# A change to a kernel

A Trainium2 kernel in raw Bass. Each change is traced through the code before it is run; then its result is given, and at the end why.

## The inputs

From the reference program:

~~~python
D_MODEL = 1024
BATCH = 1
SEQ = 256
DEPTH = 2
CTX_LEN = 256
GRID_W = 64
FN_GROUPS = 4
FN_GROUP_DIM = 128
FN_WIDTH = FN_GROUPS * FN_GROUP_DIM
DA_HEADS = 4
DA_HEAD_DIM = 64
DA_V_DIM = 2 * DA_HEAD_DIM
DA_QK_WIDTH = DA_HEADS * 2 * DA_HEAD_DIM
DA_V_WIDTH = DA_HEADS * DA_V_DIM
DA_Q_BLOCK = 128
NA_HEADS = 8
NA_HEAD_DIM = 64
NA_WIDTH = NA_HEADS * NA_HEAD_DIM
NA_ROWS = 8
NA_COLS = 16
NA_Q_BLOCK_W = 16
NA_K_BLOCK_W = 32
ROPE_THETA = 10000.0
ROPE_AXIS_DIM = DA_HEAD_DIM // 2
N_BRANCH = 3
PROJ_SPLITS = (
    FN_WIDTH,
    FN_WIDTH + DA_QK_WIDTH,
    FN_WIDTH + 2 * DA_QK_WIDTH,
    FN_WIDTH + 2 * DA_QK_WIDTH + DA_V_WIDTH,
    FN_WIDTH + 2 * DA_QK_WIDTH + DA_V_WIDTH + NA_WIDTH,
    FN_WIDTH + 2 * DA_QK_WIDTH + DA_V_WIDTH + 2 * NA_WIDTH,
    FN_WIDTH + 2 * DA_QK_WIDTH + DA_V_WIDTH + 3 * NA_WIDTH,
)
PROJ_WIDTH = PROJ_SPLITS[-1] + N_BRANCH * D_MODEL
D_FF = 2816
CONV_W = 3
N_MOD = 6
NORM_EPS = 1e-6
SUBLN_EPS = 1e-5
NEG_INF = -1e30
def setup_inputs(seed=0):
    out = dict(first_inputs(seed))
    for name, value in second_inputs(seed + 1).items():
        if name != "x":
            out[name + "_2"] = value
    return out
def setup_inputs(seed=0):
    import zlib
    import numpy as np
    out = dict(_drawn_inputs(seed))
    spreads = {}
    factors = {'g_mix': 8.0,
     'g_ffn': 5.57,
     'b_gate': 8.0,
     'lam': 3.034,
     'subln_g': 8.0,
     'rpb': 8.0,
     'conv_b': 5.706,
     'ffn1_norm_2': 4.843,
     'mix_norm_2': 3.89,
     'ffn2_norm_2': 6.025,
     'kv_norm_2': 8.0,
     'nsa_k_norm_2': 8.0,
     'cmp_pos_k_2': 8.0,
     'cmp_pos_v_2': 24.592,
     'nsa_q_norm_2': 8.0}
    for name, (base, spread) in spreads.items():
        noise = np.random.default_rng([zlib.crc32(name.encode()), seed]).standard_normal(out[name].shape)
        drawn = base * np.exp(spread * noise) if base else spread * noise
        out[name] = __import__('jax').numpy.asarray(drawn.astype(out[name].dtype))
    for name, factor in factors.items():
        out[name] = (out[name] * factor).astype(out[name].dtype)
    return out
~~~

## The kernel

This version passes the check below. Parts that the changes do not touch are left out, as marked.

~~~python
import itertools
import math
import numpy as np
import concourse.bass as bass
from concourse import mybir
from contextlib import ExitStack
F32 = mybir.dt.float32
F32R = mybir.dt.float32r
# ... lines 9 to 18 stand in the diff
    _SMALL += [(f"b_ada{_l}", 48), (f"g_mix{_l}", 8), (f"g_ffn{_l}", 8), (f"b_gate{_l}", 24),
               (f"subln_g{_l}", 1), (f"conv_w{_l}", 132), (f"conv_b{_l}", 44), (f"lam{_l}", 4),
               (f"ffn1_norm{_l}", 8), (f"mix_norm{_l}", 8), (f"ffn2_norm{_l}", 8)]
# ... lines 22 to 28 left out
_CC = [("ident", 128), ("ones", 128), ("bones", 128)]
# ... lines 30 to 32 left out
def _offsets(items, base=0):
# ... lines 34 to 42 left out
class Queue:
    def __init__(self, sem):
        self.sem, self.items, self.n, self.seen = sem, [], 0, {}
    def wait(self, tokens):
        for t in tokens:
# ... lines 48 to 53 left out
            if self.seen.get(id(sem), 0) < value:
                self.seen[id(sem)] = value
                self.items.append(("wait", sem, value))
    def __call__(self, fn, *after):
        self.wait(after)
        self.items.append(("inc", fn, self.sem, 1))
        self.n += 1
        return (self.sem, self.n)
    def quiet(self, fn, *after):
        self.wait(after)
        self.items.append(("run", fn))
# ... lines 65 to 79 left out
        self.ap, self.free = ap, []
class Slab:
    pass
def _emit(nc, mem, dram, plan):
    dry = plan is None
    plan = [] if dry else plan
    S, V, P, G, SP = (Queue(mem["sem"][n]) for n in ("act", "dve", "pe", "pool", "sp"))
    H, AH, AL, BH, BL, Y, F = (mem[n] for n in ("H", "AH", "AL", "BH", "BL", "Y", "F"))
    TMP, SQ, RS, BI, PV, CC, CX = (mem[n] for n in ("TMP", "SQ", "RS", "BI", "PV", "CC", "CX"))
    MOD, G1, G2, ST, LM, SC = (mem[n] for n in ("MOD", "G1", "G2", "ST", "LM", "SC"))
    RAWB, WH, WL, GT = mem["RAWB"], mem["WH"], mem["WL"], mem["GT"]
    act, dve, pe = nc.scalar, nc.vector, nc.tensor
    stt = dve.scalar_tensor_tensor
    def mark(name):
        MARKS.append((name, sum(x[0] != 'wait' for x in P.items)))
# ... lines 95 to 97 left out
    def cc(name):
        a, b = OC[name]
        return CC[:, a:b]
# ... lines 101 to 106 stand in the diff
        sem = mem["side"][side_n[0]]
        side_n[0] += 1
        G.wait(after)
        G.items.append(("inc", lambda: nc.gpsimd.dma_start(dst, src), sem, 16))
        return (sem, 16)
# ... lines 112 to 117 stand in the diff
        bank_n[0] += 1
        b.was, b.free = b.free, None
        return b
    class Ring:
        def __init__(self, aps, free=()):
            self.t = [Bank(a) for a in aps]
            for t in self.t:
# ... lines 125 to 131 stand in the diff
            self.i += 1
            b.was, b.free = b.free, None
            return b
    tmps = Ring([TMP[:, i, :] for i in range(4)])
    sqs = Ring([SQ[:, i, :] for i in range(2)])
    gts = Ring([GT[:, i, :] for i in range(2)])
    loaded, slabs = {}, {}
# ... lines 139 to 149 stand in the diff
        SP.wait([raw_free[slot]])
# ... lines 151 to 201 stand in the diff
        terms = list(terms)
        n = len(terms)
        tok = None
        P.wait(after)
        for i, (a, b, *w) in enumerate(terms):
            P.wait(w)
            f = (lambda a=a, b=b, i=i: pe.matmul(out, a, b, start=start and i == 0,
                                                  stop=stop and i == n - 1))
            if i == n - 1:
                tok = P(f)
            else:
                P.quiet(f)
        return tok
    def split_terms(s, c0, xh, xl, after, k_of=lambda k: k):
        for k in range(s.kt):
            h, l = s.hi[:, k, c0:c0 + 128], s.lo[:, k, c0:c0 + 128]
            t = after[k] if isinstance(after, Each) else after
# ... lines 219 to 230 stand in the diff
    def mixed(a, b):
        gens = [a, b]
        while gens:
            for g in list(gens):
                try:
                    next(g)
                    yield
                except StopIteration:
                    gens.remove(g)
    def finish(gen):
        for _ in gen:
            pass
# ... lines 243 to 273 stand in the diff
                    yield
    def weave(main, filler, n_main, n_fill):
        owed = 0.0
        for _ in main:
            owed += n_fill / n_main
            while owed >= 1:
                owed -= 1
                next(filler, None)
        for _ in filler:
            pass
        flush()
    def split_to(dh, dl, src, *after):
        t = S(lambda: act.activation(dh, src, ACT.Copy), *after)
        return V(lambda: dve.tensor_tensor(dl, src, dh.bitcast(F32), ALU.subtract), t)
    def rstd(b, T, count, eps, t):
        t = V(lambda: dve.tensor_scalar(RS[:, 0:T], b.ap[:, 0:T], 1.0 / count, eps, ALU.mult, ALU.add), t)
        b.free = [t]
        t = V(lambda: dve.reciprocal(RS[:, 0:T], RS[:, 0:T]), t)
        return S(lambda: act.activation(RS[:, 0:T], RS[:, 0:T], ACT.Sqrt), t)
    class Norm:
        def __init__(self, T, at_once=False):
# ... lines 295 to 321 left out
        def split(self, segs, last_use, a0=0):
            self.sum()
            ready = Each()
            for k in range(8):
                m = tmps.take()
                for c0, c1, gain, shift in segs:
                    tv = V(_stt_norm(stt, m.ap[:, c0:c1], H, RS, k, c0, c1, gain), self.tr, m.was)
# ... lines 329 to 337 left out
                ready.append(tl)
            return ready
    t_pv = side_load(PV[:, :], dram["small"])
    t_cc = side_load(CC[:, :], dram["consts"])
    t_x = [side_load(H[:, :, 0:256], dram["xT"]), side_load(H[:, :, 256:512], dram["ctxT"])]
    t_c1 = side_load(CX[:, 0:NC1], dram["consts1"])
# ... lines 344 to 346 left out
    for i, n in enumerate(("c", "c_ctx")):
        t_sc = S(lambda i=i, n=n: act.activation(sc_v[:, :, i], sm(n), ACT.Silu))
    def ada(l, n0, n1):
# ... lines 350 to 361 stand in the diff
        bias = sm(f"b_ada{l}", n0, n)[:, :, None].to_broadcast([128, n, 2])
        t = V(lambda: dve.tensor_tensor(MOD[:, l, n0:n1, :], b.ap[:, 0:2 * n].rearrange("p (n s) -> p n s", s=2),
                                        bias, ALU.add), t)
        b.free = [t]
        for want, dst, g in ((8, G1, "g_mix"), (32, G2, "g_ffn")):
            if n0 <= want < n1:
                for s_ in range(2):
                    V(lambda want=want, dst=dst, g=g, s_=s_: stt(dst[:, l, :, s_], MOD[:, l, want:want + 8, s_], 1.0,
                                                                 sm(f"{g}{l}"), ALU.add, ALU.mult), t)
# ... lines 371 to 404 stand in the diff
    V.wait([t_cc, t_x])
    def layer(l, nrm):
        T = 512 if l == 0 else 256
        nq = T // 128
        w_in = dram["w_in"][l]
        lam_init = 0.8 - 0.6 * math.exp(-0.3 * l)
        xa = lambda k: AH[:, k, 0:T]
        xl = lambda k: AL[:, k, 0:T]
# ... lines 413 to 415 left out
        t_a = nrm.split([(0, 256, lambda k: G1[:, l, k, 0:1], mod(l, 0, 0)),
                         (256, 512, lambda k: G1[:, l, k, 1:2], mod(l, 0, 1))], P.last())
# ... lines 418 to 423 left out
        lb.free = [t]
# ... lines 425 to 511 left out
        obanks = {}
# ... lines 513 to 515 left out
        def da1(u):
            h, qt = u
            while h // 2 not in have:
                next(filler, None)
            n0 = 0 if qt < 2 else 256
            n = 512 - n0
            i = (h * nq + qt) % 2
            out = []
            for m in range(2):
                b = bank()
                r = slice(m * 64, m * 64 + 64)
                t = products(b.ap[:, 0:n], [(q_of(h)[r, qt * 128:qt * 128 + 128], k_of(h)[r, n0:512])],
                             [b.was, have[h // 2]])
                col = 4 * i + 2 * m
                t = V(lambda b=b, col=col: dve.tensor_reduce(ST[:, col:col + 1], b.ap[:, 0:n], AX.X, ALU.max, negate=True), t, S.last())
                p = tmps.take()
                t = S(lambda b=b, col=col, p=p: act.activation(p.ap[:, 0:n], b.ap[:, 0:n], ACT.Exp, bias=ST[:, col:col + 1],
# ... lines 533 to 539 stand in the diff
            def sums():
                b = bank()
                t1 = products(b.ap[:, 0:T], [(ones, q.ap[:, 0:T])], [t, b.was])
                q.free = [t1]
                def scale():
                    t2 = rstd(b, T, 128, 1e-5, [t1, V.last()])
                    m = tmps.take()
                    t3 = V(lambda: stt(m.ap[:, 0:T], q_of(h)[:, 0:T], g_sub, RS[:, 0:T], ALU.mult, ALU.mult), t2, m.was)
                    t_db[h] = split_to(BH[:, 4 + h, 0:T], BL[:, 4 + h, 0:T], m.ap[:, 0:T], t3)
                    m.free = [t_db[h]]
                put_off.append(scale)
            put_off.append(sums)
        def da2(u, st):
            h, qt = u
            n, ((p0, t0), (p1, t1)) = st
            c = 4 * ((h * nq + qt) % 2)
            t = V(lambda: dve.reciprocal(ST[:, 8 + c:12 + c], ST[:, c:c + 4]), t1)
            t = V(lambda: dve.tensor_tensor(ST[:, 8 + c:9 + c], ST[:, 11 + c:12 + c], LM[:, 0:1], ALU.mult), t, t_lam)
# ... lines 558 to 576 stand in the diff
        have = {}
        def ev_q(j):
            def ev(n, ps, t, b):
                return [S(lambda: act.activation(q_of(2 * j + n)[:, 0:T], ps, ACT.Copy, scale=0.125), t, fprev)]
# ... lines 581 to 585 left out
        def na_qk(j):
            yield from gemm(w_in, 2048 + 256 * j, 256, T, xa, xl, t_a, ev_q(j))
            yield from gemm(w_in, 2560 + 256 * j, 256, 512, fa, fl, t_a, ev_k(j))
# ... lines 589 to 593 left out
        t_nc = Each([None] * 4)
        def load_bias(h):
            dst = BI[:, (h % 2) * 512:(h % 2) * 512 + 512]
# ... lines 597 to 599 left out
        def na1(u):
            h, qt = u
# ... lines 602 to 606 left out
            b = bank()
            r = slice((h % 2) * 64, (h % 2) * 64 + 64)
            t = products(b.ap[:, 0:n], [(q_of(h // 2)[r, qt * 128:qt * 128 + 128], k_of(h // 2)[r, n0:512])],
                         [b.was, have[h // 4]])
            if qt < 2:
                bi = BI[:, (h % 2) * 512 + qt * 256:(h % 2) * 512 + qt * 256 + 256]
                t = V(lambda: dve.tensor_tensor(b.ap[:, 0:256], b.ap[:, 0:256], bi, ALU.add), t, bias_t[h])
                if qt == 1 and h + 2 < 8:
                    bi_free[h % 2] = [t]
                    load_bias(h + 2)
            col = 2 * i
            t = V(lambda: dve.tensor_reduce(ST[:, col:col + 1], b.ap[:, 0:n], AX.X, ALU.max, negate=True), t, S.last())
            p = tmps.take()
# ... lines 620 to 645 stand in the diff
        mark(f"w_out{l}")
        pdone = P.last()
        t_yh = Each(split_to(BH[:, k, 0:T], BL[:, k, 0:T], Y[:, k, 0:T], V.last(), pdone) for k in range(8))
        def residual(part):
            def ev(n, ps, t, b, hook=None):
                for s_ in range(T // 256):
                    hs = H[:, n, s_ * 256:s_ * 256 + 256]
                    g = mod(l, part, s_)(n)
                    t1 = V(lambda hs=hs, g=g, s_=s_: stt(hs, ps[:, s_ * 256:s_ * 256 + 256], g, hs, ALU.mult, ALU.add), t, V.last())
                if hook:
                    hook.add(n)
                return [t1]
# ... lines 658 to 663 left out
        t_a = nrm.split(segs[:T // 256], P.last())
        wide = Ring([F[:, i, :] for i in range(12)], [P.last(), S.last(), V.last()])
        def up_conv(tile, store):
            cw = lambda j: sm(f"conv_w{l}", j * 44 + tile, 1)
            cb = sm(f"conv_b{l}", tile, 1)
            def ev(ps, t):
                m = wide.take()
                tt = S(lambda: act.activation(m.ap[:, 0:T], ps, ACT.Identity, bias=cb, scale=cw(1)), t, m.was)
                for s_ in range(T // 256):
                    a, e = s_ * 256, s_ * 256 + 256
                    t1 = V(lambda a=a, e=e: stt(m.ap[:, a + 1:e], ps[:, a:e - 1], cw(0), m.ap[:, a + 1:e], ALU.mult, ALU.add), tt)
                    t1 = V(lambda a=a, e=e: stt(m.ap[:, a:e - 1], ps[:, a + 1:e], cw(2), m.ap[:, a:e - 1], ALU.mult, ALU.add), t1)
# ... lines 676 to 687 left out
        finish(ffn(dram["w_up"][l], dram["w_down"][l], T, xa, xl, t_a, up_conv, act_pair_conv, residual(5), nrm))
        return nrm
    def ffn(w_up, w_down, T, xa, xl, t_a, up, pair, res, hook):
        chunks = [list(range(c, min(c + 4, 22))) for c in range(0, 22, 4)]
        half_free = [P.last(), P.last()]
        ready = {}
        def do_up(ci):
            base = (ci % 2) * 4
            ready[ci] = Each()
            for a0 in range(0, len(chunks[ci]), 2):
# ... lines 698 to 710 stand in the diff
                        yield
                for j in range(2):
                    ready[ci].append(pair(base + a0 + j, store[j], store[2 + j], half_free[ci % 2]))
                yield
        def do_down(ci, hook=None):
# ... lines 716 to 729 stand in the diff
                yield
        for ci in range(len(chunks)):
            yield from do_up(ci)
            if ci:
                yield from do_down(ci - 1)
        yield from do_down(len(chunks) - 1, hook)
# ... lines 736 to 739 left out
    T = 256
    t_c2 = side_load(CX[:, 0:NC2], dram["consts2"], P.last(), V.last())
    xa = lambda k: AH[:, k, 0:T]
    xl = lambda k: AL[:, k, 0:T]
# ... lines 744 to 747 left out
    FF = F[:, :, :].rearrange("p a b -> p (a b)")
    YY = Y[:, :, :].rearrange("p a b -> p (a b)")
    def gains(name):
        return [(0, 256, lambda k: sm(name, k, 1), None)]
    def swiglu(w1, w2, t_a, nrm):
        wide = Ring([Y[:, 5 + i // 2, (i % 2) * 256:(i % 2) * 256 + 256] for i in range(6)]
                    + [H[:, i, 256:512] for i in range(4)], [P.last(), S.last(), V.last()])
        def up(tile, store):
            def ev(ps, t):
# ... lines 757 to 761 left out
                a, ta = store[tile % 2]
# ... lines 763 to 771 left out
        def res(n, ps, t, b, hook=None):
# ... lines 773 to 786 left out
    t_a = Norm(T, True).split(gains("ffn1_norm0"), P.last())
# ... lines 788 to 790 left out
    t_a = nrm.split(gains("mix_norm0"), P.last())
# ... lines 792 to 800 left out
    def ev_sv(tt, c, ps, t):
        dst = FF[:, 4096 + tt * 1024 + c:4096 + tt * 1024 + c + 256]
# ... lines 803 to 813 left out
    t_o = Each([None] * 8)
# ... lines 815 to 818 left out
    def sb1(h):
        while h // 4 not in have:
            next(sb_fill, None)
        r = slice((h % 2) * 64, (h % 2) * 64 + 64)
        q = FF[r, (h // 2) * 256:(h // 2) * 256 + 256]
        k = FF[r, 2048 + (h // 2) * 256:2048 + (h // 2) * 256 + 256]
        b = bank()
        products(b.ap[:, 0:256], [(k[:, 0:128], q)], [b.was, have[h // 4]])
        t = products(b.ap[:, 256:384], [(k[:, 128:256], q[:, 128:256])], [])
        z = b.ap[:, 0:384]
        e, ls, L = ys.take(), ys.take(), ys.take()
        t = S(lambda: act.activation(e.ap, z, ACT.Abs), t, e.was)
        t = S(lambda: act.activation(e.ap, e.ap, ACT.Exp, scale=-1.0), t)
        t = S(lambda: act.activation(e.ap, e.ap, ACT.Ln, bias=1.0), t)
        t = V(lambda: stt(ls.ap, z, 0.0, e.ap, ALU.min, ALU.subtract), t, ls.was)
        e.free = [t]
# ... lines 835 to 841 stand in the diff
        P.quiet(lambda: pe.matmul(b.ap[:, 0:256], tri, L.ap[:, 0:256], start=True, stop=False), t, b.was)
        P.quiet(lambda: pe.matmul(b.ap[:, 128:256], ones, L.ap[:, 256:384], start=False, stop=True))
        t = P(lambda: pe.matmul(b.ap[:, 256:384], tri, L.ap[:, 256:384], start=True, stop=True))
        L.free = [t]
        t = V(lambda: dve.tensor_tensor(ls.ap, b.ap[:, 0:384], ls.ap, ALU.add), t)
        b.free = [t]
        t = S(lambda: act.activation(ls.ap, ls.ap, ACT.Exp), t)
        t = V(lambda: dve.tensor_tensor(ends(ls.ap), ends(ls.ap), past2, ALU.mult), t)
        def out():
            if h % 2 == 0:
                sbo[h // 2] = bank()
            ob = sbo[h // 2]
            r = slice((h % 2) * 64, (h % 2) * 64 + 64)
            v = lambda tt: FF[:, 4096 + tt * 1024 + h * 64:4096 + tt * 1024 + h * 64 + 64]
            P.quiet(lambda: pe.matmul(ob.ap[r, 0:256], v(0), ls.ap[:, 0:256], start=True, stop=False), t, ob.was, t_v)
            t1 = P(lambda: pe.matmul(ob.ap[r, 128:256], v(1), ls.ap[:, 256:384], start=False, stop=True))
            ls.free = [t1]
            if h % 2:
# ... lines 860 to 869 stand in the diff
    mark("ffn2_0")
    t_a = nrm.split(gains("ffn2_norm0"), P.last())
    nrm = Norm(T)
    finish(swiglu(dram["f2_in"][0], dram["f2_out"][0], t_a, nrm))
    mark("kv_ffn1_1")
    t_a = nrm.split(gains("ffn1_norm1"), P.last())
    t_a2 = nrm.split(gains("kv_norm"), P.last(), a0=256)
    K2S = FF[:, 0:1024].rearrange("p (g t) -> p g t", g=4)
    K2W = FF[:, 1024:2048].rearrange("p (g t) -> p g t", g=4)
    VS = FF[:, 2048:2560].rearrange("p (a c) -> p a c", a=2)
    VW = FF[:, 2560:3072].rearrange("p (a c) -> p a c", a=2)
    KC = FF[:, 3072:3132]
    VC = FF[0:15, 3136:3392].rearrange("p (g d) -> p g d", g=4)
# ... lines 883 to 946 left out
    def kv_phase():
        A2 = slice(256, 512)
        yield from gemm(wkv, 0, 256, T, xa2, xl2, t_a2, ev_x2(0), fine=False)
        yield from gemm(wkv, 256, 256, T, xa2, xl2, t_a2, ev_x2(1), fine=False)
        t_x2 = [S.last(), V.last()]
        for i, n in enumerate(("pos_k", "pos_v")):
            bk = BK[i].rearrange("p (k g n) -> p g n k", k=16, g=4)
            pos = sm(n)
            for g in range(4):
                for half in range(2):
                    src = X2[i][:, g, half * 16:half * 16 + 240].rearrange("p (n k two) -> p n k two", n=15, k=8)[:, :, :, 0]
                    add = pos[:, None, half * 8:half * 8 + 8].to_broadcast([128, 15, 8])
                    dst = bk[:, g, :, half * 8:half * 8 + 8]
                    t_bk = V(lambda src=src, add=add, dst=dst: dve.tensor_tensor(dst, src, add, ALU.add), t_x2, fprev)
            yield
        yield from gemm_tok(wkv, 768, 256, range(2), t_a2, ev_val(VS), A=A2, fine=False)
# ... lines 963 to 974 stand in the diff
        t_hid = S.last()
        yield from gemm(wkv, 512, 256, T, xa2, xl2, t_a2, ev_key(K2S, 1), fine=False)
        kb = bank()
        t = products(kb.ap[0:64, 0:60], [(W2[0][:, j, :], HID[0][:, j, :]) for j in range(2)], [t_hid, t_w2, kb.was])
        def fin_kc(x, y, t):
            for half in range(2):
                t1 = V(lambda half=half: dve.tensor_tensor(KC[half * 64:half * 64 + 64, :], x, y, ALU.add), t, fprev)
            return [t1]
        head_norm_rope(kb.ap[0:64, 0:60], 60, sm("k_norm", 0, 1)[0:64, :], cx(O2, "cosc")[0:64, :], cx(O2, "sinc")[0:64, :],
                       cx(O2, "rot2")[0:64, 0:64], t, 64, ones[0:64, 0:64], fin_kc, kb)
        vb = bank()
        for g in range(4):
            t = products(vb.ap[0:15, g * 64:g * 64 + 64], [(HID[1][:, j, g * 15:g * 15 + 15], W2[1][:, j, :]) for j in range(2)],
                         [t_hid, t_w2, vb.was])
        vb.free = [V(lambda: dve.tensor_copy(FF[0:15, 3136:3392], vb.ap[0:15, 0:256]), t, fprev)]
        yield
        yield from gemm_tok(wkv, 1280, 256, range(2), t_a2, ev_val(VW), A=A2, fine=False)
        yield from gemm(wkv, 1024, 256, T, xa2, xl2, t_a2, ev_key(K2W, 2), fine=False)
# ... lines 993 to 996 left out
    t_a = nrm.split(gains("mix_norm1"), P.last())
    fprev = [P.last(), S.last(), V.last()]
    win = dram["nsa_in"][0]
# ... lines 1000 to 1002 left out
    def ns_q(j):
        def ev(n, ps, t, b):
            dst = FF[:, 4096 + (2 * j + n) * 256:4352 + (2 * j + n) * 256]
            def fin(x, y, t):
                return [V(lambda: dve.tensor_tensor(dst, x, y, ALU.add), t, fprev)]
            head_norm_rope(ps, 256, qn8, cx(O2, "cos2"), cx(O2, "sin2"), cx(O2, "rot2"), [t, t_q8], 128, bones, fin, b)
        yield from gemm(win, 256 * j, 256, T, xa, xl, t_a, ev)
        for _ in range(4):
            tick()
            yield
# ... lines 1013 to 1019 stand in the diff
            terms = []
            for k in range(8):
                terms += [(AH[:, k, tk], s.hi[:, k, :], t_a[k]), (AH[:, k, tk], s.lo[:, k, :]), (AL[:, k, tk], s.hi[:, k, :])]
            t = products(b.ap[:, 0:48], terms, [b.was, s.ready])
            b.free = [S(lambda tt=tt, b=b: act.activation(YY[:, tt * 48:tt * 48 + 48], b.ap[:, 0:48], ACT.Sigmoid), t, fprev)]
        done(s, t)
# ... lines 1026 to 1034 left out
    pcs = Ring([YY[:, 512 + i * 128:640 + i * 128] for i in range(4)], fprev)
    no = {}
    t_o = Each([None] * 8)
    def ns1(u):
        h, qt = u
# ... lines 1040 to 1044 left out
        nk = 128 * (qt + 1)
# ... lines 1046 to 1049 left out
        t = products(bc.ap[:, 0:15], [(q, KC[r, g * 15:g * 15 + 15])], [bc.was])
        sw = b.ap[:, 0:2 * nk].rearrange("p (a c) -> p a c", a=2)
        c = 8 * i
        ta = V(lambda: dve.tensor_tensor(sw[:, :, nk - 128:nk], sw[:, :, nk - 128:nk], caus, ALU.add), t)
        tb = V(lambda: dve.tensor_tensor(bc.ap[:, 0:15], bc.ap[:, 0:15], cx(O2, "cmask")[:, qt * 15:qt * 15 + 15], ALU.add), t)
        t = V(lambda: dve.tensor_reduce(ST[:, c + 1:c + 3], sw, AX.X, ALU.max, negate=True), ta, S.last())
        t = V(lambda: dve.tensor_reduce(ST[:, c:c + 1], bc.ap[:, 0:15], AX.X, ALU.max, negate=True), tb)
        p, pc = tmps.take(), pcs.take()
        S(lambda: act.activation(p.ap[:, 0:nk], sw[:, 0, :], ACT.Exp, bias=ST[:, c + 1:c + 2],
                                 accum_out=ST[:, c + 4:c + 5]), t, p.was)
        t = S(lambda: act.activation(p.ap[:, nk:2 * nk], sw[:, 1, :], ACT.Exp, bias=ST[:, c + 2:c + 3],
                                     accum_out=ST[:, c + 5:c + 6]))
        b.free = [t]
# ... lines 1063 to 1069 stand in the diff
        g = h // 4
        t = V(lambda: dve.reciprocal(ST[:, c + 3:c + 6], ST[:, c + 3:c + 6]), t)
        t = V(lambda: dve.tensor_tensor(ST[:, c + 3:c + 6], ST[:, c + 3:c + 6], GA[:, qt, :, h], ALU.mult), t, t_ga)
# ... lines 1073 to 1109 stand in the diff
    mark("ffn2_1")
    t_a = nrm.split(gains("ffn2_norm1"), P.last())
    finish(swiglu(dram["f2_in"][1], dram["f2_out"][1], t_a, None))
    mark("end")
    SP.wait([V.last()])
    SP.items.append(("inc", lambda: nc.sync.dma_start(dram["out"], H[:, :, 0:256]), mem["outsem"], 16))
    SP.wait([(mem["outsem"], 16)])
    return plan, dict(sync=SP, scalar=S, vector=V, tensor=P, gpsimd=G), side_n[0]
def _stt_norm(stt, dst, H, RS, k, c0, c1, gain):
    return lambda: stt(dst, H[:, k, c0:c1], gain(k), RS[:, c0:c1], ALU.mult, ALU.mult)
def _act_id(act, dst, src, bias):
# ... lines 1121 to 1133 left out
def build(nc, dram):
    ctx = ExitStack()
    with ctx:
        def sb(name, shape, dt=F32):
            return ctx.enter_context(nc.sbuf_tensor(name, shape, dt))
        def sem(name):
            return ctx.enter_context(nc.semaphore(name))
        mem = dict(H=sb("H", [128, 8, 512]), AH=sb("AH", [128, 8, 512], F32R), AL=sb("AL", [128, 8, 512], F32R),
                   BH=sb("BH", [128, 8, 512], F32R), BL=sb("BL", [128, 8, 512], F32R), Y=sb("Y", [128, 8, 512]),
                   F=sb("F", [128, 12, 512]), TMP=sb("TMP", [128, 4, 512]), SQ=sb("SQ", [128, 2, 512]), GT=sb("GT", [128, 2, 512]),
                   RS=sb("RS", [128, 512]), BI=sb("BI", [128, 1024]), PV=sb("PV", [128, NSM]),
# ... lines 1145 to 1151 stand in the diff
        mem["side"] = [sem(f"s_side{i}") for i in range(NSIDE)]
        mem["outsem"] = sem("s_out")
        plan, _, _ = _emit(nc, mem, dram, None)
        _, queues, _ = _emit(nc, mem, dram, plan)
        block = ctx.enter_context(nc.Block())
        @block.sync
        def _(eng):
            queues["sync"].play(eng)
        @block.scalar
        def _(eng):
            queues["scalar"].play(eng)
        @block.vector
        def _(eng):
            queues["vector"].play(eng)
        @block.tensor
        def _(eng):
            queues["tensor"].play(eng)
        @block.gpsimd
        def _(eng):
# ... lines 1171 to 1196 left out
    c1 = np.concatenate([cs, rot, cos, sin], 1)
    rot2 = np.zeros((128, 128))
    for base in (0, 64):
# ... lines 1200 to 1207 left out
        for base in (0, 64):
# ... lines 1209 to 1245 left out
    c0 = np.clip(qc - 8, 0, 48)
# ... lines 1247 to 1260 left out
    arrays, dram = {}, {}
    for name, v in host.items():
        arrays[f"in_{name}"] = v
        dram[name] = nc.dram_tensor(f"in_{name}", v.shape, F32, kind="ExternalInput").ap()
# ... lines 1265 to 1269 left out
~~~

## The check

Each version is built for the chip and then run in the instruction-level simulator with its race detector on. The run must end, and the outputs must be finite and agree with the reference within bounds. A version can fail by a data race, a semaphore race, a deadlock, NaN or inf, wrong values, a read of memory that it has not written, or a refusal by the build. The simulator fills memory that was never written with NaN and refuses most reads of bytes that still belong to an earlier tile. The race detector takes semaphore waits and drains, with what follows from them, as order. Queue order serves between TensorE's matmuls and transposes, except in the row-tile case below; on another engine it does not order a compute instruction's write after an earlier compute instruction's read, whatever the distance. It also counts as data races, when nothing orders them, two engines on one PSUM bank and 32-partition quadrant, reads included; two matmuls from different row tiles of one tiling mode into one bank and quadrant; and two Pool instructions in which different Q7 cores both read or both write the same 16 partitions, the cores being counted from each operand's start partition. A wait on an engine's compute instruction covers its earlier compute instructions. Most reads of SBUF or PSUM bytes last written under another tensor's name are refused, padding included.

## Change 1, to the kernel above

~~~diff
--- before.py
+++ after.py
@@ -9,10 +9,10 @@
 ALU = mybir.AluOpType
 ACT = mybir.ActivationFunctionType
 AX = mybir.AxisListType
-SPLIT, RAW = "split", "raw"
 NR = 3
-NW = 2
+NW = 4
 SLAB = 2048
+PIECE = 1024
 DFF = 2816
 _SMALL = [("c", 8), ("c_ctx", 8)]
 for _l in range(2):
@@ -101,6 +101,7 @@
     def cx(table, name):
         a, b = table[name]
         return CX[:, a:b]
+    put_off = []
     ident, ones, bones = cc("ident"), cc("ones"), cc("bones")
     side_n = [0]
     def side_load(dst, src, *after):
@@ -112,6 +113,8 @@
     banks = [Bank(b) for b in mem["banks"]]
     bank_n = [0]
     def bank():
+        while all(b.free is None for b in banks):
+            tick()
         while banks[bank_n[0] % 8].free is None:
             bank_n[0] += 1
         b = banks[bank_n[0] % 8]
@@ -125,7 +128,9 @@
                 t.free = list(free)
             self.i = 0
         def take(self):
-            assert any(t.free is not None for t in self.t), "ring held"
+            while all(t.free is None for t in self.t):
+                assert put_off, "ring held"
+                tick()
             while self.t[self.i % len(self.t)].free is None:
                 self.i += 1
             b = self.t[self.i % len(self.t)]
@@ -139,11 +144,11 @@
     raw_free = [[] for _ in range(NR)]
     w_free = [[] for _ in range(NW)]
     w_busy = [False] * NW
-    cur, w_count, split_next = [0], [0], [0]
+    cur, w_count, split_next = [0], [0], [0, 0]
     def emit_load(j):
         if j >= len(plan) or j in loaded:
             return
-        src, kt, cols, kind = plan[j]
+        src, kt, cols, cuts = plan[j]
         slot = j % NR
         dst = RAWB[:, slot, 0:kt * cols].rearrange("p (k c) -> p k c", k=kt)
         sem = mem["rawsem"][slot]
@@ -151,51 +156,53 @@
         SP.items.append(("inc", lambda: nc.sync.dma_start(dst, src), sem, 16))
         loaded[j] = (sem, 16 * (j // NR + 1))
         s = Slab()
-        s.j, s.raw, s.kt, s.cols, s.ready = j, dst, kt, cols, loaded[j]
+        s.j, s.raw, s.kt, s.cols, s.ready, s.pieces = j, dst, kt, cols, loaded[j], []
         slabs[j] = s
-    def emit_split(j):
+    def emit_split(j, i):
         s = slabs[j]
+        k0, k1, c0, c1 = plan[j][3][i]
         w = w_count[0] % NW
         w_count[0] += 1
         w_busy[w] = True
-        n = s.kt * s.cols
-        raw = RAWB[:, j % NR, 0:n]
-        hi, lo = WH[:, w, 0:n], WL[:, w, 0:n]
-        t = S(lambda: act.activation(hi, raw, ACT.Copy), s.ready, w_free[w])
-        t2 = [V(lambda: dve.tensor_tensor(lo, raw, hi.bitcast(F32), ALU.subtract), t)]
-        s.w = w
-        s.hi = hi.rearrange("p (k c) -> p k c", k=s.kt)
-        s.lo = lo.rearrange("p (k c) -> p k c", k=s.kt)
-        s.ready = t2
-        raw_free[j % NR] = t2
-        emit_load(j + NR)
-    def slab(src, kt, cols, kind=SPLIT):
+        n = (k1 - k0) * (c1 - c0)
+        raw = s.raw[:, k0:k1, c0:c1]
+        p = Slab()
+        p.w, p.kt = w, k1 - k0
+        p.hi = WH[:, w, 0:n].rearrange("p (k c) -> p k c", k=k1 - k0)
+        p.lo = WL[:, w, 0:n].rearrange("p (k c) -> p k c", k=k1 - k0)
+        t = S(lambda: act.activation(p.hi, raw, ACT.Copy), s.ready, w_free[w])
+        p.ready = V(lambda: dve.tensor_tensor(p.lo, raw, p.hi.bitcast(F32), ALU.subtract), t)
+        s.pieces.append(p)
+        if i == len(plan[j][3]) - 1:
+            raw_free[j % NR] = [p.ready]
+            emit_load(j + NR)
+    def slab(src, kt, cols, cuts=()):
         j = cur[0]
         cur[0] += 1
         if dry:
-            plan.append((src, kt, cols, kind))
+            plan.append((src, kt, cols, cuts))
             emit_load(j)
         if j == 0 and not dry:
             for i in range(NR):
                 emit_load(i)
+        return slabs[j]
+    def piece(s, i):
         while split_next[0] < len(plan):
-            k = split_next[0]
-            if plan[k][3] == RAW:
-                split_next[0] += 1
+            k, m = split_next
+            if m >= len(plan[k][3]):
+                split_next[:] = [k + 1, 0]
                 continue
             if k not in loaded or w_busy[w_count[0] % NW]:
                 break
-            emit_split(k)
-            split_next[0] += 1
-        assert split_next[0] > j or kind == RAW
-        return slabs[j]
-    def done(s, tok):
-        if plan[s.j][3] == RAW:
-            raw_free[s.j % NR] = [tok]
-            emit_load(s.j + NR)
-        else:
-            w_free[s.w] = [tok]
-            w_busy[s.w] = False
+            emit_split(k, m)
+            split_next[1] = m + 1
+        return s.pieces[i]
+    def done(p, tok):
+        w_free[p.w] = [tok]
+        w_busy[p.w] = False
+    def raw_done(s, tok):
+        raw_free[s.j % NR] = [tok]
+        emit_load(s.j + NR)
     def w_src(w, k0, kt, c0, cols):
         return w[k0 * 128:(k0 + kt) * 128, c0:c0 + cols].rearrange("(k p) c -> p k c", p=128)
     def products(out, terms, after, start=True, stop=True):
@@ -219,12 +226,12 @@
             yield h, xh(k), t
             yield h, xl(k), t
             yield l, xh(k), t
-    put_off = []
     def tick():
-        now = list(put_off)
-        put_off.clear()
-        for f in now:
-            f()
+        for _ in range(len(put_off)):
+            if put_off:
+                put_off.pop(0)()
+    def later(ticks, f):
+        put_off.append(f if ticks == 1 else lambda: later(ticks - 1, f))
     def flush():
         while put_off:
             tick()
@@ -243,31 +250,38 @@
         flush()
     def gemm(w, col0, ncols, T, xh, xl, after, evac, kt=8, k0=0, width=256, fine=True):
         for c in range(0, ncols, width):
-            s = slab(w_src(w, k0, kt, col0 + c, width), kt, width)
+            per = PIECE // (kt * 128)
+            s = slab(w_src(w, k0, kt, col0 + c, width), kt, width,
+                     [(0, kt, i * 128, (i + per) * 128) for i in range(0, width // 128, per)])
             for j in range(width // 128):
+                if j % per == 0:
+                    p = piece(s, j // per)
                 b = bank()
-                t = products(b.ap[:, 0:T], split_terms(s, j * 128, xh, xl, after), [b.was, s.ready])
-                if j == width // 128 - 1:
-                    done(s, t)
+                t = products(b.ap[:, 0:T], split_terms(p, j % per * 128, xh, xl, after), [b.was, p.ready])
+                if j % per == per - 1:
+                    done(p, t)
                 tick()
                 b.free = evac((c // 128) + j, b.ap[:, 0:T], t, b)
                 if fine or j == width // 128 - 1:
                     yield
     def gemm_tok(w, col0, ncols, tiles, after, evac, A=slice(0, 512), fine=True):
         for c in range(0, ncols, 256):
-            s = slab(w_src(w, 0, 8, col0 + c, 256), 8, 256)
+            s = slab(w_src(w, 0, 8, col0 + c, 256), 8, 256, [(0, 4, 0, 256), (4, 8, 0, 256)])
+            ps = [piece(s, 0), piece(s, 1)]
             for i, tt in enumerate(tiles):
                 b = bank()
                 def terms():
                     for k in range(8):
                         h, l = AH[:, k, A][:, tt * 128:tt * 128 + 128], AL[:, k, A][:, tt * 128:tt * 128 + 128]
-                        t = after[k]
-                        yield h, s.hi[:, k, :], t
-                        yield h, s.lo[:, k, :], t
-                        yield l, s.hi[:, k, :], t
-                t = products(b.ap[:, 0:256], terms(), [b.was, s.ready])
+                        t = [after[k], ps[k // 4].ready]
+                        wh, wl = ps[k // 4].hi[:, k % 4, :], ps[k // 4].lo[:, k % 4, :]
+                        yield h, wh, t
+                        yield h, wl, ps[k // 4].ready
+                        yield l, wh, t
+                t = products(b.ap[:, 0:256], terms(), [b.was, ps[0].ready])
                 if i == len(tiles) - 1:
-                    done(s, t)
+                    done(ps[0], t)
+                    done(ps[1], t)
                 tick()
                 b.free = evac(tt, c, b.ap[:, 0:256], t)
                 if fine or i == len(tiles) - 1:
@@ -350,12 +364,12 @@
         b = bank()
         t = None
         for c in range(n0, n1, 2):
-            s = slab(w_src(dram["w_ada"][l], 0, 8, c * 128, 256), 8, 256, RAW)
+            s = slab(w_src(dram["w_ada"][l], 0, 8, c * 128, 256), 8, 256)
             for j in range(2):
                 o = b.ap[:, 2 * (c - n0 + j):2 * (c - n0 + j) + 2]
                 t = products(o, [(s.raw[:, k, j * 128:j * 128 + 128], sc_v[:, k, :]) for k in range(8)],
                              [s.ready, t_sc, b.was])
-            done(s, t)
+            raw_done(s, t)
             if c + 2 < n1:
                 yield
         n = n1 - n0
@@ -371,34 +385,34 @@
         yield
     def mod(l, part, s_):
         return lambda k: MOD[:, l, part * 8 + k, s_:s_ + 1]
-    def attend_pv(w_ap, nk, v_of, out_ps, oinfo, t_w):
-        tb = bank()
-        for i in range(nk):
-            f = (lambda i=i: pe.transpose(tb.ap[:, i * 128:i * 128 + 128], w_ap[:, i * 128:i * 128 + 128], ident))
-            if i < nk - 1:
-                P.quiet(f, t_w, tb.was)
-            else:
-                t = P(f, t_w, tb.was)
-        pt = sqs.take()
-        t = S(lambda: act.activation(pt.ap[:, 0:nk * 128], tb.ap[:, 0:nk * 128], ACT.Copy), t, pt.was)
-        tb.free = [t]
-        t = products(out_ps, [(v_of(i), pt.ap[:, i * 128:i * 128 + 128]) for i in range(nk)], [t, oinfo])
-        pt.free = [t]
-        return t
+    def attend_pv(w, nk, v_at, out_ps, t_w, then):
+        def turn():
+            tb = bank()
+            for i in range(nk):
+                f = (lambda i=i: pe.transpose(tb.ap[:, i * 128:i * 128 + 128], w.ap[:, i * 128:i * 128 + 128], ident))
+                if i < nk - 1:
+                    P.quiet(f, t_w, tb.was)
+                else:
+                    t = P(f, t_w, tb.was)
+            w.free = [t]
+            pt = sqs.take()
+            t1 = S(lambda: act.activation(pt.ap[:, 0:nk * 128], tb.ap[:, 0:nk * 128], ACT.Copy), t, pt.was)
+            tb.free = [t1]
+            def out():
+                o, was = out_ps()
+                t2 = products(o, [(v_at(i), pt.ap[:, i * 128:i * 128 + 128]) for i in range(nk)], [t1, was])
+                pt.free = [t2]
+                then(t2)
+            later(1, out)
+        later(1, turn)
     q_of = lambda i: F[:, i, :]
     k_of = lambda i: F[:, 4 + i, :]
     v_of = lambda tt: F[:, 8 + tt, :]
-    def run_units(units, stage1, stage2):
-        prev = None
+    def run_units(units, first):
         for u in units:
             tick()
-            st = stage1(u)
-            if prev is not None:
-                stage2(*prev)
-            prev = (u, st)
+            first(u)
             yield
-        stage2(*prev)
-        yield
     mark("ada0")
     finish(ada(0, 0, 16))
     S.wait([t_cc, t_x])
@@ -533,7 +547,7 @@
                                                                accum_out=ST[:, col + 1:col + 2]), t, p.was)
                 b.free = [t]
                 out.append((p, t))
-            return n, out
+            later(1, lambda: da2(u, (n, out)))
         def subln(h):
             q = sqs.take()
             t = S(lambda: act.activation(q.ap[:, 0:T], q_of(h)[:, 0:T], ACT.Square), q.was, S.last())
@@ -558,19 +572,19 @@
             ta = V(lambda: dve.tensor_scalar(p0.ap[:, 0:n], p0.ap[:, 0:n], ST[:, 9 + c:10 + c], None, ALU.mult), t)
             t = V(lambda: stt(p0.ap[:, 0:n], p1.ap[:, 0:n], ST[:, 8 + c:9 + c], p0.ap[:, 0:n], ALU.mult, ALU.add), ta)
             p1.free = [t]
-            if qt == 0:
-                obanks[h] = bank()
-            ob = obanks[h]
             k0 = 4 - n // 128
-            t = attend_pv(p0.ap, n // 128, lambda j: F[:, 8 + k0 + j, h * 128:h * 128 + 128],
-                          ob.ap[:, qt * 128:qt * 128 + 128], ob.was, t)
-            p0.free = [t]
-            if qt == nq - 1:
-                ob.free = [S(lambda: act.activation(q_of(h)[:, 0:T], ob.ap[:, 0:T], ACT.Copy), t)]
-                subln(h)
+            def out_ps():
+                if qt == 0:
+                    obanks[h] = bank()
+                return obanks[h].ap[:, qt * 128:qt * 128 + 128], obanks[h].was
+            def then(t):
+                if qt == nq - 1:
+                    obanks[h].free = [S(lambda: act.activation(q_of(h)[:, 0:T], obanks[h].ap[:, 0:T], ACT.Copy), t)]
+                    subln(h)
+            attend_pv(p0, n // 128, lambda j: F[:, 8 + k0 + j, h * 128:h * 128 + 128], out_ps, t, then)
         mark(f"da_att{l}")
         filler = itertools.chain(da_qk(1), mixed(merge(0, "w_a", 0, t_fa), ada(0, 16, 48) if l == 0 else iter(())))
-        weave(run_units([(h, qt) for h in range(4) for qt in range(nq)], da1, da2), filler, 4 * nq,
+        weave(run_units([(h, qt) for h in range(4) for qt in range(nq)], da1), filler, 4 * nq,
               4 + 16 + (16 if l == 0 else 0))
         mark(f"na_proj{l}")
         fprev = [P.last(), S.last(), V.last()]
@@ -620,26 +634,28 @@
             t = S(lambda: act.activation(p.ap[:, 0:n], b.ap[:, 0:n], ACT.Exp, bias=ST[:, col:col + 1],
                                          accum_out=ST[:, col + 1:col + 2]), t, p.was)
             b.free = [t]
-            return n, col, p, t
+            later(1, lambda: na2(u, (n, col, p, t)))
         def na2(u, st):
             h, qt = u
             n, col, p, t = st
             t = V(lambda: dve.reciprocal(ST[:, 8 + col:9 + col], ST[:, col + 1:col + 2]), t)
             t = V(lambda: dve.tensor_scalar(p.ap[:, 0:n], p.ap[:, 0:n], ST[:, 8 + col:9 + col], None, ALU.mult), t)
-            if qt == 0 and h % 2 == 0:
-                obanks[h // 2] = bank()
-            ob = obanks[h // 2]
             k0 = 4 - n // 128
             r = slice((h % 2) * 64, (h % 2) * 64 + 64)
-            t = attend_pv(p.ap, n // 128, lambda j: F[:, 8 + k0 + j, h * 64:h * 64 + 64],
-                          ob.ap[r, qt * 128:qt * 128 + 128], ob.was, t)
-            p.free = [t]
-            if qt == nq - 1 and h % 2 == 1:
-                t_nc[h // 2] = split_to(BH[:, h // 2, 0:T], BL[:, h // 2, 0:T], ob.ap[:, 0:T], t)
-                ob.free = [t_nc[h // 2]]
+            def out_ps():
+                if qt == 0 and h % 2 == 0:
+                    obanks[h // 2] = bank()
+                ob = obanks[h // 2]
+                return ob.ap[r, qt * 128:qt * 128 + 128], ob.was
+            def then(t):
+                if qt == nq - 1 and h % 2 == 1:
+                    ob = obanks[h // 2]
+                    t_nc[h // 2] = split_to(BH[:, h // 2, 0:T], BL[:, h // 2, 0:T], ob.ap[:, 0:T], t)
+                    ob.free = [t_nc[h // 2]]
+            attend_pv(p, n // 128, lambda j: F[:, 8 + k0 + j, h * 64:h * 64 + 64], out_ps, t, then)
         mark(f"na_att{l}")
         filler = itertools.chain(na_qk(1), mixed(merge(1, "w_b", 4, t_db), ada(1, 0, 48) if l == 0 else iter(())))
-        weave(run_units([(h, qt) for h in range(8) for qt in range(nq)], na1, na2), filler, 8 * nq,
+        weave(run_units([(h, qt) for h in range(8) for qt in range(nq)], na1), filler, 8 * nq,
               4 + 16 + (24 if l == 0 else 0))
         mark(f"merge_c{l}")
         finish(merge(2, "w_c", 0, t_nc))
@@ -698,13 +714,13 @@
                 h0 = chunks[ci][a0]
                 store = []
                 for part in range(2):
-                    s = slab(w_src(w_up, 0, 8, part * DFF + h0 * 128, 256), 8, 256)
+                    s = slab(w_src(w_up, 0, 8, part * DFF + h0 * 128, 256), 8, 256, [(0, 8, 0, 128), (0, 8, 128, 256)])
                     for j in range(2):
+                        p = piece(s, j)
                         b = bank()
                         ps = b.ap[:, 0:T]
-                        t = products(ps, split_terms(s, j * 128, xa, xl, t_a), [b.was, s.ready])
-                        if j == 1:
-                            done(s, t)
+                        t = products(ps, split_terms(p, 0, xa, xl, t_a), [b.was, p.ready])
+                        done(p, t)
                         tick()
                         b.free = up(part * 22 + h0 + j, store)(ps, t)
                     if part == 0:
@@ -716,14 +732,16 @@
             base = (ci % 2) * 4
             kt = len(chunks[ci])
             for c in range(2):
-                s = slab(w_src(w_down, chunks[ci][0], kt, c * 512, 512), kt, 512)
+                s = slab(w_src(w_down, chunks[ci][0], kt, c * 512, 512), kt, 512, [(0, kt, 0, 256), (0, kt, 256, 512)])
                 for j in range(4):
+                    if j % 2 == 0:
+                        p = piece(s, j // 2)
                     b = bank()
                     ps = b.ap[:, 0:T]
-                    t = products(ps, split_terms(s, j * 128, lambda k: BH[:, base + k, 0:T],
-                                                 lambda k: BL[:, base + k, 0:T], ready[ci]), [b.was, s.ready])
-                    if j == 3:
-                        done(s, t)
+                    t = products(ps, split_terms(p, j % 2 * 128, lambda k: BH[:, base + k, 0:T],
+                                                 lambda k: BL[:, base + k, 0:T], ready[ci]), [b.was, p.ready])
+                    if j % 2:
+                        done(p, t)
                     tick()
                     b.free = res(c * 4 + j, ps, t, b, hook)
                 half_free[ci % 2] = t
@@ -835,7 +853,7 @@
         t = V(lambda: dve.tensor_tensor(L.ap, ls.ap, z, ALU.subtract), t, L.was)
         b.free = [t]
         t = V(lambda: dve.tensor_tensor(ends(L.ap), ends(L.ap), past2, ALU.mult), t, t_c2)
-        return ls, L, t
+        later(2, lambda: sb2(h, (ls, L, t)))
     def sb2(h, st):
         ls, L, t = st
         b = bank()
@@ -860,10 +878,10 @@
                 i = h // 2
                 t_o[i] = split_to(BH[:, i, 0:T], BL[:, i, 0:T], ob.ap[:, 0:T], t1)
                 ob.free = [t_o[i]]
-        put_off.append(out)
+        later(1, out)
     mark("sb_att")
     sb_fill = itertools.chain(sb_qk(1), sb_qk(2), sb_qk(3))
-    weave(run_units(range(16), sb1, sb2), sb_fill, 16, 13)
+    weave(run_units(range(16), sb1), sb_fill, 16, 13)
     mark("sb_out")
     nrm = Norm(T)
     finish(gemm(dram["sb_out"][0], 0, 1024, T, bh, bl, t_o, add_res(nrm)))
@@ -963,12 +981,12 @@
         for i, n in enumerate(("k_w1", "v_w1")):
             bs = [bank(), bank()]
             for half in range(2):
-                s = slab(w_src(dram[n], half * 8, 8, 0, 256), 8, 256, RAW)
+                s = slab(w_src(dram[n], half * 8, 8, 0, 256), 8, 256)
                 for j in range(2):
                     terms = [(s.raw[:, k, j * 128:j * 128 + 128], BK[i][:, (half * 8 + k) * 60:(half * 8 + k) * 60 + 60])
                              for k in range(8)]
                     t = products(bs[j].ap[:, 0:60], terms, [s.ready, t_bk, bs[j].was], start=half == 0, stop=half == 1)
-                done(s, t)
+                raw_done(s, t)
             for j in range(2):
                 bs[j].free = [S(lambda i=i, j=j, b=bs[j]: act.activation(HID[i][:, j, :], b.ap[:, 0:60], ACT.Silu), t, fprev)]
             yield
@@ -1013,7 +1031,7 @@
         flush()
         have[j] = [V.last(), S.last()]
     def ns_gates():
-        s = slab(w_src(win, 0, 8, 1024, 48), 8, 48)
+        s = piece(slab(w_src(win, 0, 8, 1024, 48), 8, 48, [(0, 8, 0, 48)]), 0)
         for tt in range(2):
             b = bank()
             tk = slice(tt * 128, tt * 128 + 128)
@@ -1063,7 +1081,7 @@
         t = S(lambda: act.activation(pc.ap[:, 0:15], bc.ap[:, 0:15], ACT.Exp, bias=ST[:, c:c + 1],
                                      accum_out=ST[:, c + 3:c + 4]), pc.was)
         bc.free = [t]
-        return nk, c, p, pc, t
+        later(1, lambda: ns2(u, (nk, c, p, pc, t)))
     def ns2(u, st):
         h, qt = u
         nk, c, p, pc, t = st
@@ -1073,37 +1091,39 @@
         V(lambda: dve.tensor_scalar(p.ap[:, 0:nk], p.ap[:, 0:nk], ST[:, c + 4:c + 5], None, ALU.mult), t)
         V(lambda: dve.tensor_scalar(p.ap[:, nk:2 * nk], p.ap[:, nk:2 * nk], ST[:, c + 5:c + 6], None, ALU.mult))
         t = V(lambda: dve.tensor_scalar(pc.ap[:, 0:15], pc.ap[:, 0:15], ST[:, c + 3:c + 4], None, ALU.mult))
-        tb, tc = bank(), bank()
         nb = nk // 64
-        for j in range(nb):
-            P.quiet(lambda j=j: pe.transpose(tb.ap[:, j * 128:j * 128 + 128], p.ap[:, j * 128:j * 128 + 128], ident), t, tb.was)
-        t = P(lambda: pe.transpose(tc.ap[0:15, 0:128], pc.ap[:, 0:15], ident), tc.was)
-        p.free = [t]
-        pt, ptc = sqs.take(), pcs.take()
-        pc.free = [t]
-        ta = S(lambda: act.activation(pt.ap[:, 0:nb * 128], tb.ap[:, 0:nb * 128], ACT.Copy), t, pt.was)
-        tb.free = [ta]
-        tv = V(lambda: dve.tensor_copy(ptc.ap[0:15, :], tc.ap[0:15, 0:128]), t, ptc.was)
-        tc.free = [tv]
-        def out():
-            if qt == 0 and h % 2 == 0:
-                no[h // 2] = bank()
-            ob = no[h // 2]
-            r = slice((h % 2) * 64, (h % 2) * 64 + 64)
-            terms = [(VC[:, g, :], ptc.ap[0:15, 0:128])]
+        def turn():
+            tb, tc = bank(), bank()
             for j in range(nb):
-                vx = VS if j < nb // 2 else VW
-                terms.append((vx[:, j % (nb // 2), g * 64:g * 64 + 64], pt.ap[:, j * 128:j * 128 + 128]))
-            t = products(ob.ap[r, qt * 128:qt * 128 + 128], terms, [ta, tv, ob.was])
-            pt.free = ptc.free = [t]
-            if qt == 1 and h % 2 == 1:
-                i = h // 2
-                t_o[i] = split_to(BH[:, i, 0:T], BL[:, i, 0:T], ob.ap[:, 0:T], t)
-                ob.free = [t_o[i]]
-        out()
+                P.quiet(lambda j=j: pe.transpose(tb.ap[:, j * 128:j * 128 + 128], p.ap[:, j * 128:j * 128 + 128], ident), t, tb.was)
+            t1 = P(lambda: pe.transpose(tc.ap[0:15, 0:128], pc.ap[:, 0:15], ident), tc.was)
+            p.free = [t1]
+            pc.free = [t1]
+            pt, ptc = sqs.take(), pcs.take()
+            ta = S(lambda: act.activation(pt.ap[:, 0:nb * 128], tb.ap[:, 0:nb * 128], ACT.Copy), t1, pt.was)
+            tb.free = [ta]
+            tv = V(lambda: dve.tensor_copy(ptc.ap[0:15, :], tc.ap[0:15, 0:128]), t1, ptc.was)
+            tc.free = [tv]
+            def out():
+                if qt == 0 and h % 2 == 0:
+                    no[h // 2] = bank()
+                ob = no[h // 2]
+                r = slice((h % 2) * 64, (h % 2) * 64 + 64)
+                terms = [(VC[:, g, :], ptc.ap[0:15, 0:128])]
+                for j in range(nb):
+                    vx = VS if j < nb // 2 else VW
+                    terms.append((vx[:, j % (nb // 2), g * 64:g * 64 + 64], pt.ap[:, j * 128:j * 128 + 128]))
+                t = products(ob.ap[r, qt * 128:qt * 128 + 128], terms, [ta, tv, ob.was])
+                pt.free = ptc.free = [t]
+                if qt == 1 and h % 2 == 1:
+                    i = h // 2
+                    t_o[i] = split_to(BH[:, i, 0:T], BL[:, i, 0:T], ob.ap[:, 0:T], t)
+                    ob.free = [t_o[i]]
+            later(1, out)
+        later(1, turn)
     mark("ns_att")
     ns_fill = itertools.chain(ns_q(1), ns_q(2), ns_q(3))
-    weave(run_units([(h, qt) for h in range(16) for qt in range(2)], ns1, ns2), ns_fill, 32, 24)
+    weave(run_units([(h, qt) for h in range(16) for qt in range(2)], ns1), ns_fill, 32, 24)
     mark("ns_out")
     nrm = Norm(T)
     finish(gemm(dram["nsa_out"][0], 0, 1024, T, bh, bl, t_o, add_res(nrm)))
@@ -1145,7 +1165,7 @@
                    CC=sb("CC", [128, NCC]), CX=sb("CX", [128, NCX]), MOD=sb("MOD", [128, 2, 48, 2]),
                    G1=sb("G1", [128, 2, 8, 2]), G2=sb("G2", [128, 2, 8, 2]), ST=sb("ST", [128, 24]),
                    LM=sb("LM", [128, 4]), SC=sb("SC", [128, 16]), RAWB=sb("RAWB", [128, NR, SLAB]),
-                   WH=sb("WH", [128, NW, SLAB], F32R), WL=sb("WL", [128, NW, SLAB], F32R))
+                   WH=sb("WH", [128, NW, PIECE], F32R), WL=sb("WL", [128, NW, PIECE], F32R))
         mem["banks"] = [ctx.enter_context(nc.psum_tensor(f"PS{i}", [128, 512], F32)) for i in range(8)]
         mem["sem"] = {n: sem("s_" + n) for n in ("act", "dve", "pe", "pool", "sp")}
         mem["rawsem"] = [sem(f"s_raw{i}") for i in range(NR)]
~~~

### Trace

1. The hunks in order.
   - Constants: NW 2→4, PIECE=1024, kinds dropped; WH/WL become [128,4,1024].
   - `put_off` moves up; `bank()` and `Ring.take()` may call `tick()`.
   - Slabs: `emit_split(j, i)`, `piece`, `done`, `raw_done`; buffers RAWB, WH, WL, semaphores rawsem.
   - `tick` pops one entry at a time; `later` is added.
   - `gemm`, `gemm_tok`, `ada`, `do_up`, `do_down`, k_w1/v_w1 and `ns_gates` use pieces or raw slabs.
   - `attend_pv` becomes deferred `turn` and `out`; `run_units` has one stage.
   - da, na, sb and ns second stages go through `later`; they touch ST, tmps, sqs, pcs, ys and the output banks.

2. Space. WH held 2*2048 and now holds 4*1024 elements per partition; WL is the same. There is no growth.

3. Piece sizes. For kt=8, `per = PIECE // (kt * 128)` is 1, so a 256-wide slab gives (0,8,0,128) and (0,8,128,256), 1024 elements each. For kt=4, per=2 and a 512-wide slab gives two pieces of 4*256=1024. The last ffn chunk (kt=2) cuts at 256: 512 elements. `gemm_tok` gives 4*256 twice, `ns_gates` 8*48=384. All fit. Column offsets `j % per * 128` lie inside the piece, and `p.kt` serves `split_terms`.

4. Can a piece be overwritten early? Pieces take slots 0,1,2,3,0,... The fifth stops at `w_busy[w_count[0] % NW]` until `done` stores P's token; the S copy then waits `w_free[w]`, and V's `lo` write waits that S token. RAWB is released by the last piece's V token, which covers the earlier V reads, each of which waited for its S read. Then `emit_load(j + NR)`; the rawsem target 16*(j//3+1) is unchanged. This closes.

5. Could `s.pieces[i]` be missing? Pieces are split in plan order. `gemm` holds one piece, `gemm_tok` two, and four slots exist. A raw slab has empty cuts and is skipped by `m >= len(plan[k][3])`. The lines of `merge` are left out, so its slab use is not checked.

6. `gemm_tok` waits for piece 0 up front, and for k=4..7 each term carries `ps[k // 4].ready`. Both pieces are released at the last tile. This closes.

7. Deferral in da. The tick at unit 1 runs da2(0), which queues turn(0). The tick at unit 2 runs turn(0), then da2(1). The tick at unit 3 runs out(0), turn(1), da2(2). ST columns repeat every two units: does the reduce of unit 2 overwrite what da2(0) still reads? That reduce waits `S.last()`. By then turn(0) has issued its Copy on S, which waits the transposes, which wait `t_w`, the last V instruction of da2(0). The S accumulator write then waits the reduce. Extra filler ticks only move the stages earlier.

8. Rings. At da1(2), tmps holds p0 of unit 1 and gains two: 3 of 4. sqs: out(u-1) frees its slot, `subln` may take one, turn(u) takes the other; the next tick runs sums and out first. pcs peaks at 3 of 4. The ys length is left out; in sb `take` can tick and out(h-2) then frees a slot. Phase ends go through `flush()` in `weave`, so `fprev`, `t_nc` and `t_o` are read after the deferred work.

9. Late evaluation of closures. `Queue.__call__` stores `("inc", fn, self.sem, 1)`, and the functions are called in `queues["scalar"].play(eng)`, after `_emit` has returned. Any name in a lambda that is rebound or mutated later takes its last value.
   - `emit_split`: `p` and `raw` are local to the call.
   - `turn`: `tb`, `pt`, `w` are local.
   - ns and na `then`/`out`: `ob` is a local taken at emission.
   - da `then`: `S(lambda: act.activation(q_of(h)[:, 0:T], obanks[h].ap[:, 0:T], ACT.Copy), t)`. Here the dictionary lookup itself is inside the lambda. The removed code bound `ob = obanks[h]` first.

10. Does `obanks[h]` change before play? da fills keys 0..3. The na phase of the same layer runs `obanks[h // 2] = bank()` for h=0,2,4,6, so keys 0..3 again, under the same name. A fresh dictionary in a left-out line would not help, since the closure reads the layer's variable and would find na's entries. So when the Scalar queue is built, da's copy for head h reads the bank that na later held for pair h. `out_ps` returns its AP at emission, so P still wrote the right bank.

11. Is it the same bank by luck? Banks come from a counter modulo 8 that skips held ones; between da head h and na pair h lie many `bank()` calls. All eight pairs (four heads, two layers) would have to coincide, which is very unlikely.

12. What the wrong read meets. The copy waits only `t`, P's token for the correct output bank. The bank X it reads is then in ordinary rotation: score banks, transposes `tb`, gemm banks. P's next write to X waits `X.was`, the token of X's own evacuator, which need not cover this read; where that evacuator is on V or an earlier S instruction, `X.was` alone may leave the pair unordered. P work issued after `t` can also be writing X, and V's `tensor_reduce` may be reading it. The Trainium skill's PSUM page says two engines on one bank and quadrant at once collide, reads included, and the hardware does not arbitrate. The detector flags this during the run. Otherwise the copied attention output is finite but wrong, and shows at the end.

13. Remaining places. sb with `later(2, ...)` keeps FIFO order, so `sbo[h // 2]` exists before the odd head. In ns, `turn` frees pc with t1 before taking ptc, and tv waits t1. `bank()` would spin only with eight held banks and nothing queued; the printed holders are few.

14. Ranking. The late `obanks[h]` lookup is the one fault found, and it occurs in both layers. An unordered PSUM access should be met in the run before outputs are compared; wrong values are the fallback if every misdirected read happens to be ordered. The forecast is a data race.

Verdict before the run: it fails with a data race (chance of passing: 4 in 100).

### Result

The version failed with a data race.

~~~text
PsumBankConflict: PSUM bank conflict (core 0): Activation READ(PS4) and the earlier PE WRITE(PS4) both use PSUM bank 4, partitions 0-31, and nothing orders them: the earlier instruction is PE instruction #1165 and engine Activation is only synchronized with PE instructions through #1163.
Prior Instruction I-11488 :  PE Matmult out=[dt.float32@PS4_set:[[512, 128], [1, 512]]] in=[dt.float32@F_set+396800:[[6144, 64], [1, 512]], dt.float32@F_set+394752:[[6144, 64], [1, 128]]] start_tensor_calc=True stop_tensor_calc=True tile_size=(64, 128) tile_position=(64, 0)  update:S[s_pe]++1
Current Instruction I-1042 : ACT Activation wait:S[s_pe]>=161 out=[dt.float32@F_set+1024:[[6144, 128], [1, 512]]] in=[dt.float32@PS4_set:[[512, 128], [1, 512]], 0, 1, 0] func=ActivationFunctionType.Copy  update:S[s_act]++1
~~~

## Trying a fix

Steps 9 and 10 found this late lookup. The Activation copy writes F_set+1024, which is q_of(2), yet reads PS4. PE #1165 writes a K=64 score block from q_of(3) there, while the copy's wait reaches #1163. The repair must bind head 2's bank at emission.

~~~diff
--- before.py
+++ after.py
@@ -580,5 +580,6 @@
             def then(t):
                 if qt == nq - 1:
-                    obanks[h].free = [S(lambda: act.activation(q_of(h)[:, 0:T], obanks[h].ap[:, 0:T], ACT.Copy), t)]
+                    ob = obanks[h]
+                    ob.free = [S(lambda: act.activation(q_of(h)[:, 0:T], ob.ap[:, 0:T], ACT.Copy), t)]
                     subln(h)
             attend_pv(p0, n // 128, lambda j: F[:, 8 + k0 + j, h * 128:h * 128 + 128], out_ps, t, then)
~~~

The local `ob` belongs to one call of `then` and is not rebound, so the copy reads the bank that the products filled, and its release guards that same bank. The na, sb and ns stages already take a local. No wait, slot or byte is added. What remains is a fault the early stop hid, most likely in the deferred sb or ns stages, where the ring length and some index lines are left out. The printed waits appear to close, so passing is likely. Chance of passing: 85 in 100.

The patched version passed the check.

The pass confirms that the late lookup was the fault behind the message, and shows no second fault hidden by the early stop. The patch cures it: the copy now reads the bank that the products filled. It adds no wait and gives up no deferral; no other printed place has this slip. The patched version was not run on a chip.

## Why change 1 failed

The deciding rule comes from the code: `Queue.__call__` stores a lambda, and a name or dictionary entry looked up inside it is resolved at play. Before the change `ob = obanks[h]` in `da2` protected the copy, because `ob` was a local of that one call, bound at emission and not rebound when na filled the same keys. A chip would be harmed: even without a collision the copy takes another bank's contents, and the Trainium skill's PSUM page reports wrong reads when engines collide.

The trace in hindsight. Steps 9 and 10 decided the case, and both hold. Step 12 named the kind of victim, PE work issued after `t`, which the message shows.

The failing run bears out step 11 for head 2 in one layer, whose banks did not coincide; the other seven pairs are not shown. The patched version's pass, in the simulator only, brought no failure from what steps 5, 8 and 13 left open: the slab use of `merge`, the length of ys and the count of held banks. Step 14's order of faults is borne out.

To carry over. When a change moves a lookup into a lambda that a queue runs after emission, check whether the name or the dictionary entry that it looks up is rebound before the queue is played.
